# A change to a kernel

A Trainium2 kernel in raw Bass. Each change is traced through the code before it is run; then its result is given, and at the end why.

## The inputs

From the reference program:

~~~python
D_MODEL = 1024
BATCH = 1
SEQ = 512
DEPTH = 1
DEC_BATCH = 1
DEC_SEQ = 512
PAST_LEN = 128
GRID_W = 64
ROPE_THETA = 10000.0
Q_BLOCK = 128
RMS_EPS = 1e-6
GQA_HEADS = 8
GQA_KV_HEADS = 2
GQA_HEAD_DIM = 64
MLA_HEADS = 8
MLA_Q_LORA = 256
MLA_KV_LORA = 128
MLA_NOPE = 64
MLA_ROPE = 32
MLA_V = 64
D_GQA_OUT = GQA_HEADS * GQA_HEAD_DIM
D_MLA_OUT = MLA_HEADS * MLA_V
D_MIX = D_GQA_OUT + D_MLA_OUT
IN_SPLITS = (
    GQA_HEADS * GQA_HEAD_DIM,
    GQA_KV_HEADS * GQA_HEAD_DIM,
    GQA_KV_HEADS * GQA_HEAD_DIM,
    MLA_Q_LORA,
    MLA_KV_LORA,
    MLA_ROPE,
)
D_IN = sum(IN_SPLITS)
N_EXPERTS = 16
CAPACITY_FACTOR = 2
D_FF_EXPERT = 1024
kernel_name = "hybrid_gqa_mla_ec_moe_encoder"
_drawn_inputs = setup_inputs
def setup_inputs(seed: int = 0) -> dict:
    key = jax.random.key(seed)
    ks = jax.random.split(key, 24)
    f32 = jnp.float32
    def nrm(k, shape, fan_in):
        return jax.random.normal(k, shape, f32) * (fan_in ** -0.5)
    def gain(k, n):
        return 1.0 + 0.02 * jax.random.normal(k, (n,), f32)
    return {
        'x_prompt': jax.random.normal(ks[0], (BATCH, SEQ, D_MODEL), f32),
        'x_sample': jax.random.normal(ks[1], (DEC_BATCH, DEC_SEQ, D_MODEL), f32),
        'norm_attn': gain(ks[2], D_MODEL),
        'w_in': nrm(ks[3], (D_MODEL, D_IN), D_MODEL),
        'gqa_q_norm': gain(ks[4], GQA_HEAD_DIM),
        'gqa_k_norm': gain(ks[5], GQA_HEAD_DIM),
        'mla_q_a_norm': gain(ks[6], MLA_Q_LORA),
        'mla_w_uq': nrm(ks[7], (MLA_Q_LORA, MLA_HEADS * (MLA_NOPE + MLA_ROPE)), MLA_Q_LORA),
        'mla_q_nope_norm': gain(ks[8], MLA_NOPE),
        'mla_q_pe_norm': gain(ks[9], MLA_ROPE),
        'mla_kv_a_norm': gain(ks[10], MLA_KV_LORA),
        'mla_w_ukv': nrm(ks[11], (MLA_KV_LORA, MLA_HEADS * (MLA_NOPE + MLA_V)), MLA_KV_LORA),
        'mla_k_nope_norm': gain(ks[12], MLA_NOPE),
        'mla_k_pe_norm': gain(ks[13], MLA_ROPE),
        'out_norm_a': gain(ks[14], D_GQA_OUT),
        'out_norm_b': gain(ks[15], D_MLA_OUT),
        'w_o': nrm(ks[16], (D_MIX, D_MODEL), D_MIX),
        'norm_ffn': gain(ks[17], D_MODEL),
        'w_router': nrm(ks[18], (D_MODEL, N_EXPERTS), D_MODEL),
        'w_gate': nrm(ks[19], (N_EXPERTS, D_MODEL, D_FF_EXPERT), D_MODEL),
        'w_up': nrm(ks[20], (N_EXPERTS, D_MODEL, D_FF_EXPERT), D_MODEL),
        'w_down': nrm(ks[21], (N_EXPERTS, D_FF_EXPERT, D_MODEL), D_FF_EXPERT),
    }
def setup_inputs(seed=0):
    import zlib
    import numpy as np
    out = dict(_drawn_inputs(seed))
    spreads = {}
    factors = {'gqa_q_norm': 4.338,
     'gqa_k_norm': 3.893,
     'mla_q_a_norm': 3.763,
     'mla_q_nope_norm': 4.543,
     'mla_q_pe_norm': 6.606,
     'mla_k_nope_norm': 4.623,
     'mla_k_pe_norm': 7.026,
     'out_norm_a': 4.165,
     'out_norm_b': 4.308,
     'norm_ffn': 4.272}
    for name, (base, spread) in spreads.items():
        noise = np.random.default_rng([zlib.crc32(name.encode()), seed]).standard_normal(out[name].shape)
        drawn = base * np.exp(spread * noise) if base else spread * noise
        out[name] = __import__('jax').numpy.asarray(drawn.astype(out[name].dtype))
    for name, factor in factors.items():
        out[name] = (out[name] * factor).astype(out[name].dtype)
    return out
~~~

## The kernel

This version passes the check below. Parts that the changes do not touch are left out, as marked.

~~~python
from contextlib import ExitStack
import numpy as np
import concourse.bass as bass
from concourse import mybir
F32 = mybir.dt.float32
F32R = mybir.dt.float32r
U32 = mybir.dt.uint32
ALU = mybir.AluOpType
ACT = mybir.ActivationFunctionType
AX = mybir.AxisListType
P = 128
BANK = 512
EPS = 1e-6
SETS, SEQ, D = 2, 512, 1024
GRID_W, ROPE_THETA = 64, 10000.0
TS = SEQ // P
T = SETS * TS
KD = D // P
QH, KVH, HD = 8, 2, 64
MH, Q_LORA, KV_LORA, NOPE, PE_D, VD = 8, 256, 128, 64, 32, 64
QK = NOPE + PE_D
C_K = QH * HD
C_V = C_K + KVH * HD
C_CQ = C_V + KVH * HD
C_CKV = C_CQ + Q_LORA
C_KPE = C_CKV + KV_LORA
D_IN = C_KPE + PE_D
UQ = MH * QK
UKV = MH * (NOPE + VD)
KB = NOPE + PE_D + VD
HEADS = QH + MH
GROUP = QH // KVH
EXPERTS, FF = 16, 1024
CAP = 2 * SEQ // EXPERTS
CK = 4
# ... lines 36 to 39 left out
TAB = 2 * (HD + PE_D)
STATS = QH + KVH + 3
def rotary_tables():
    out = []
    for rot in (HD, PE_D):
        half = rot // 2
        inv = (ROPE_THETA ** (-np.arange(0, half, 2, dtype=np.float32) / half)).astype(np.float32)
        row = np.repeat(np.arange(SEQ // GRID_W, dtype=np.float32), GRID_W)
        col = np.tile(np.arange(GRID_W, dtype=np.float32), SEQ // GRID_W)
# ... lines 49 to 53 left out
def inverse_counts():
    a = [1 / HD] * (QH + KVH) + [1 / Q_LORA, 1 / KV_LORA, 1 / PE_D] + [1 / NOPE] * MH + [1 / PE_D] * MH
# ... lines 56 to 61 left out
    def sem(self, name):
        self.sems.append(self.nc.alloc_semaphore(f"{name}_{self.suffix}"))
        return self.sems[-1]
# ... lines 65 to 70 left out
        self.engine, self.sem, self.n = engine, sem, 0
# ... lines 72 to 76 left out
def build(nc, a, out):
# ... lines 78 to 83 left out
    with ExitStack() as ctx:
        sb = lambda name, shape, dt=F32: ctx.enter_context(nc.sbuf_tensor(name, shape, dt))
        ps = ctx.enter_context(nc.psum_tensor("ps", [P, 8, BANK], F32))
# ... lines 87 to 89 left out
        k["ident"] = sb("ident", [P, P])
        k["tab"] = sb("tab", [P, TS, TAB])
        k["gq"] = sb("gq", [P, TS, 2, HD])
        k["gk"] = sb("gk", [P, TS, 2, HD])
# ... lines 94 to 103 left out
        class Map:
            def __init__(self, at):
                self.at = at
            def __call__(self, name, shape, dt=F32):
                free = int(np.prod(shape[1:])) * 4
                t = nc.alloc_sbuf_tensor_at(name, shape, dt, offset=self.at)
                self.at += (free + 63) // 64 * 64
                return t
        rows = Map(arena)
        pj = rows("pj", [P, TS, D_IN])
        q_rows = rows("q_rows", [P, TS, MH, QK])
        kv_rows = rows("kv_rows", [P, TS, MH, KB])
        temps_at = rows.at
        stage = Map(arena)
# ... lines 118 to 120 left out
        assert stage.at <= temps_at
        tm = Map(temps_at)
# ... lines 123 to 128 left out
        temps["sq"] = tm("sq", [P, D_IN])
        temps["ra"] = tm("ra", [P, (QH + KVH) * HD])
        temps["gb"] = tm("gb", [P, TAB])
        temps["grow"] = tm("grow", [G_ROWS, P])
        temps["small"] = tm("small", [P, 128])
        weights_at = max(tm.at, temps_at + 33 * 1024 + 256)
        wm = Map(weights_at)
        w = {}
        w["whi"] = wm("whi", [P, KD, D_IN], F32R)
        w["wlo"] = wm("wlo", [P, KD, D_IN], F32R)
        w["uqhi"] = wm("uqhi", [P, 2, UQ], F32R)
# ... lines 140 to 156 stand in the diff
        wo["hi"] = om("wohi", [P, KD, D], F32R)
# ... lines 158 to 163 stand in the diff
        wo["x1"] = [om2(f"x1_{i}", [P, D]) for i in range(2)]
        wo["h2T"] = om2("h2T", [P, KD, P])
        assert om2.at <= end
        om3 = Map(temps_at)
        wo["o"] = [om3(f"o{i}", [P, D]) for i in range(2)]
        wo["x"] = [om3(f"xr{i}", [P, D]) for i in range(2)]
        wo["h2"] = [om3(f"h2_{i}", [P, D]) for i in range(2)]
        wo["gffn"] = om3("gffn", [P, D])
        wo["sq"] = om3("sqo", [P, D])
        wo["wr"] = om3("wr", [P, KD, EXPERTS])
        wo["small"] = om3("smallo", [P, 128])
        assert om3.at <= weights_at, (om3.at - weights_at)
        mm = Map(arena)
        moe = {}
        moe["raw"] = [mm(f"raw{i}", [P, CHUNK]) for i in range(RING)]
        assert mm.at <= temps_at
        mm = Map(temps_at)
        moe["hi"] = [mm(f"hi{i}", [P, CHUNK], F32R) for i in range(RING)]
        moe["lo"] = [mm(f"lo{i}", [P, CHUNK], F32R) for i in range(RING)]
# ... lines 183 to 195 left out
        assert mm.at <= end, (mm.at, end)
# ... lines 197 to 199 left out
        for s in range(SETS):
            project(nc, s, a, x_dram, k, temps, w, pj, q_rows, kv_rows, w_raw, uq_raw, ukv_raw, ps, banks, o_stored)
            attend(nc, s, a, k, att, wo, pj, q_rows, kv_rows, ps, banks, o_rows, o_stored, wo_loaded)
        route(nc, a, x_dram, k, wo, moe, ps, banks, o_rows, out_rows, h2_rows, raw_loaded, o_stored)
        experts(nc, a, k, moe, ps, banks, out, h2_dram, raw_loaded)
def project(nc, s, a, x_dram, k, tp, w, pj, q_rows, kv_rows, w_raw, uq_raw, ukv_raw, ps, banks, o_stored):
# ... lines 206 to 215 left out
    with Phase(nc, s) as phase:
        sem = phase.sem
# ... lines 218 to 231 left out
        with nc.Block() as block:
            @block.sync
            def _(sp):
                sp.dma_start(x[0][:], x_dram[TS * s]).then_inc(x_loaded[0], 16)
                if first:
                    sp.wait_ge(rows_set, 1)
                    for row, name, n in ((G_ATTN, "norm_attn", D), (G_QA, "mla_q_a_norm", Q_LORA),
                                         (G_KVA, "mla_kv_a_norm", KV_LORA), (G_OUT, "out_norm_a", C_K),
                                         (G_OUT + C_K // P, "out_norm_b", MH * VD)):
# ... lines 241 to 253 left out
            def _(pool):
                steps = Steps(pool, psteps)
                if first:
# ... lines 257 to 259 left out
                    at = 0
                    for name, n in (("gqa_q_norm", HD), ("gqa_k_norm", HD), ("mla_q_pe_norm", PE_D), ("mla_k_pe_norm", PE_D)):
                        pool.dma_start(tp["gb"][:, at:at + n], a[name].partition_broadcast(P)).then_inc(tables_loaded, 16)
                        at += n
                    steps.did(pool.memset(k["minus_half"][:], -0.5))
                    steps.did(pool.memset(k["ident"][:], 0.0))
                    steps.wait()
                    pool.affine_select(out=k["ident"][:], in_=k["ident"][:], compare_op=ALU.not_equal, fill=1.0,
                                       base=0, pattern=[[-1, P]], channel_multiplier=1).then_inc(ident_ready, 1)
                    pool.wait_ge(const_loaded, 16)
                def inverse_root(dst, src, done):
                    steps.did(pool.tensor_scalar(src, src, 1.0, EPS, ALU.mult, ALU.add))
                    steps.wait()
                    pool.tensor_tensor(dst, src, k["minus_half"][:, 0:src.shape[1]], ALU.pow).then_inc(done, 1)
                def mean(src, at):
                    steps.did(pool.tensor_tensor(src, src, k["invn"][:, at:at + src.shape[1]], ALU.mult))
                    steps.wait()
                for t in range(TS + 2):
                    if t < TS:
                        pool.wait_ge(ssx_done, t + 1)
                        steps.did(pool.tensor_scalar(ssx[:, t:t + 1], ssx[:, t:t + 1], 1.0 / D, 0.0, ALU.mult, ALU.add))
# ... lines 281 to 294 left out
            def _(pe):
                if first:
                    pe.wait_ge(ident_ready, 1)
                    pe.wait_ge(gains_loaded, 7 * 16)
                    pe.transpose(ps[:, 5, 0:G_ROWS], tp["grow"][:], k["ident"][0:G_ROWS, 0:G_ROWS]).then_inc(gt_ready, 1)
                for t in range(TS + 2):
                    if t < TS:
# ... lines 302 to 304 left out
                        for b in range(2):
                            for i in range(4):
                                c = 4 * b + i
                                last = pe.transpose(xt_ps[b][:, i * P:(i + 1) * P], x[t % 2][:, c * P:(c + 1) * P], k["ident"][:])
                            last.then_inc(xt_ready, 1)
                    if t >= 2:
# ... lines 311 to 314 left out
                        for n in range(2):
                            cols = slice(n * BANK, (n + 1) * BANK)
                            pe.matmul(u_ps[:, cols], chi[:, 2, :], w["ukvhi"][:, cols], start=True, stop=False)
                            pe.matmul(u_ps[:, cols], chi[:, 2, :], w["ukvlo"][:, cols], start=False, stop=False)
                            last = pe.matmul(u_ps[:, cols], clo[:, 2, :], w["ukvhi"][:, cols], start=False, stop=True)
                        last.then_inc(ukv_done, 1)
                    if t < TS:
                        if t:
                            pe.wait_ge(pj_done, 2 * t)
                        for c in range(KD):
# ... lines 325 to 327 left out
                            for lhs, rhs in ((xhi, "whi"), (xhi, "wlo"), (xlo, "whi")):
                                for lo, up in chunks:
                                    last = pe.matmul(pj_ps[:, lo:up], lhs[:, c, :], w[rhs][:, c, lo:up],
                                                     start=(c == 0 and rhs == "whi" and lhs is xhi),
                                                     stop=(c == KD - 1 and lhs is xlo))
                        last.then_inc(proj_done, 1)
                    if 1 <= t <= TS:
# ... lines 335 to 340 left out
                        for i in range(3):
                            last = pe.transpose(c_ps[:, i * P:(i + 1) * P], pj[:, u, C_CQ + i * P:C_CQ + (i + 1) * P], k["ident"][:])
                        last.then_inc(ct_ready, 1)
# ... lines 344 to 349 left out
                        for n in range(2):
                            dst = u_ps[:, n * BANK:n * BANK + half]
                            for i in range(2):
                                for lhs, rhs in ((chi, "uqhi"), (chi, "uqlo"), (clo, "uqhi")):
                                    last = pe.matmul(dst, lhs[:, i, :], w[rhs][:, i, n * half:(n + 1) * half],
                                                     start=(i == 0 and rhs == "uqhi" and lhs is chi), stop=(i == 1 and lhs is clo))
                        last.then_inc(uq_done, 1)
            @block.scalar
            def _(act):
                def split_weights():
                    act.wait_ge(gcol_ready, 2)
                    for i in range(KD):
                        act.wait_ge(w_loaded[i], 16)
                        act.activation(w["whi"][:, i, :], w_raw[:, i, :], ACT.Copy,
                                       scale=k["gcol"][:, G_ATTN + i:G_ATTN + i + 1]).then_inc(whi_done, 1)
                    act.wait_ge(u_loaded, 32)
                    for i in range(2):
                        act.activation(w["uqhi"][:, i, :], uq_raw[:, i, :], ACT.Copy,
                                       scale=k["gcol"][:, G_QA + i:G_QA + i + 1]).then_inc(whi_done, 1)
                    act.activation(w["ukvhi"][:], ukv_raw[:], ACT.Copy, scale=k["gcol"][:, G_KVA:G_KVA + 1]).then_inc(whi_done, 1)
                for t in range(TS + 2):
                    if t < TS:
# ... lines 372 to 376 left out
                        for b in range(2):
# ... lines 378 to 380 left out
                            act.activation(xhi[:, 4 * b:4 * b + 4, :], xt_ps[b].rearrange("p (a c) -> p a c", a=4),
                                           ACT.Copy).then_inc(xhi_done, 1)
                        if first and t == 0:
                            split_weights()
                    if t >= 2:
# ... lines 386 to 388 left out
                        act.activation(kv_rows[:, u, :, 0:NOPE], nope, ACT.Copy).then_inc(kn_done, 1)
                    if t < TS:
# ... lines 391 to 398 left out
                        act.activation(pj[:, t, :], pj_ps, ACT.Copy, scale=rx[:, t:t + 1]).then_inc(pj_done, 1)
                        act.activation(sq[:], pj_ps, ACT.Square, scale=rx[:, t:t + 1]).then_inc(pj_done, 1)
                    if 1 <= t <= TS:
# ... lines 402 to 405 left out
                        act.activation(chi[:], c_ps.rearrange("p (a c) -> p a c", a=3), ACT.Copy).then_inc(chi_done, 1)
                        act.wait_ge(uq_done, u + 1)
                        act.activation(q_rows[:, u].rearrange("p (n h) c -> p n (h c)", n=2),
                                       ps[:, 6:8, 0:half], ACT.Copy).then_inc(q_copied, 1)
            @block.vector
            def _(dve):
# ... lines 412 to 414 left out
                def rotate(rows_ap, heads, rot, tab_ap, tmp):
# ... lines 416 to 425 left out
                    return dve.tensor_tensor(rows_ap, rows_ap, tmp.rearrange("p (h c) -> p h c", h=heads), ALU.add)
                def split_weights():
                    for i in range(KD):
                        dve.wait_ge(whi_done, i + 1)
                        dve.scalar_tensor_tensor(out=w["wlo"][:, i, :], in0=w_raw[:, i, :], scalar=k["gcol"][:, G_ATTN + i:G_ATTN + i + 1],
                                                 in1=w["whi"][:, i, :].bitcast(F32), op0=ALU.mult, op1=ALU.subtract).then_inc(wlo_done, 1)
                    for i in range(2):
                        dve.wait_ge(whi_done, KD + 1 + i)
                        dve.scalar_tensor_tensor(out=w["uqlo"][:, i, :], in0=uq_raw[:, i, :], scalar=k["gcol"][:, G_QA + i:G_QA + i + 1],
                                                 in1=w["uqhi"][:, i, :].bitcast(F32), op0=ALU.mult, op1=ALU.subtract).then_inc(wlo_done, 1)
                    dve.wait_ge(whi_done, KD + 3)
                    dve.scalar_tensor_tensor(out=w["ukvlo"][:], in0=ukv_raw[:], scalar=k["gcol"][:, G_KVA:G_KVA + 1],
                                             in1=w["ukvhi"][:].bitcast(F32), op0=ALU.mult, op1=ALU.subtract).then_inc(wlo_done, 1)
                def tables():
                    dve.wait_ge(tables_loaded, 5 * 16)
                    at = 0
                    for name, rot, c0 in (("gq", HD, 0), ("gk", HD, 0), ("gqp", PE_D, 2 * HD), ("gkp", PE_D, 2 * HD)):
                        g = tp["gb"][:, at:at + rot]
                        gv = g.rearrange("p (a b q) -> p a b q", a=2, b=2)
                        at += rot
# ... lines 446 to 454 left out
                if first:
# ... lines 456 to 458 left out
                    dve.tensor_scalar(k["gcol"][:, G_QN:G_QN + 1], k["gcol"][:, G_QN:G_QN + 1], float(QK) ** -0.5, None,
                                      ALU.mult).then_inc(gcol_ready, 1)
                for t in range(TS + 2):
                    if t < TS:
                        for b in range(2):
                            dve.wait_ge(xhi_done, 2 * t + b + 1)
                            hi = xhi[:, 4 * b:4 * b + 4, :]
                            dve.tensor_tensor(xlo[:, 4 * b:4 * b + 4, :], xt_ps[b].rearrange("p (a c) -> p a c", a=4),
                                              hi.bitcast(F32), ALU.subtract).then_inc(xlo_done, 1)
# ... lines 468 to 470 left out
                    if t >= 2:
# ... lines 472 to 474 left out
                        value = u_ps.rearrange("p (h c) -> p h c", h=MH)[:, :, NOPE:NOPE + VD]
                        dve.tensor_copy(kv_rows[:, u, :, QK:KB], value).then_inc(v_done, 1)
                        kn = kv_rows[:, u, :, 0:NOPE]
# ... lines 478 to 481 left out
                        dve.tensor_reduce(ssk, tmp, AX.X, ALU.add).then_inc(stat_k, 1)
                        steps.did(dve.tensor_copy(kv_rows[:, u, :, NOPE:QK],
                                                  pj[:, u, C_KPE:D_IN].unsqueeze(1).to_broadcast([P, MH, PE_D])))
# ... lines 485 to 489 left out
                        steps.did(dve.tensor_reduce(ssb[:, 0:MH], tmp, AX.X, ALU.add))
                        steps.wait()
                        tmp2 = ra[:, 0:MH * PE_D].rearrange("p (h c) -> p h c", h=MH)
                        steps.did(dve.tensor_tensor(tmp2, q[:, :, NOPE:QK], q[:, :, NOPE:QK], ALU.mult))
                        steps.wait()
                        dve.tensor_reduce(ssb[:, MH:2 * MH], tmp2, AX.X, ALU.add).then_inc(stat_b, 1)
# ... lines 496 to 500 left out
                        steps.did(dve.tensor_tensor(q[:, :, NOPE:QK], q[:, :, NOPE:QK], broadcast(rsb[:, MH:2 * MH], MH, PE_D), ALU.mult))
                        steps.wait()
                        steps.did(rotate(q[:, :, NOPE:QK], MH, PE_D, k["gqp"][:, u], ra[:, 0:MH * PE_D]))
                        steps.wait()
                    if 1 <= t <= TS:
                        u = t - 1
                        dve.wait_ge(chi_done, u + 1)
                        dve.tensor_tensor(clo[:], c_ps.rearrange("p (a c) -> p a c", a=3), chi[:].bitcast(F32),
                                          ALU.subtract).then_inc(clo_done, 1)
                    if t < TS:
                        row = pj[:, t, :]
                        dve.wait_ge(pj_done, 2 * t + 2)
                        heads = QH + KVH
                        steps.did(dve.tensor_reduce(ssa[:, heads:heads + 1], sq[:, C_CQ:C_CKV], AX.X, ALU.add))
                        steps.did(dve.tensor_reduce(ssa[:, heads + 1:heads + 2], sq[:, C_CKV:C_KPE], AX.X, ALU.add))
                        steps.did(dve.tensor_reduce(ssa[:, heads + 2:heads + 3], sq[:, C_KPE:D_IN], AX.X, ALU.add))
                        dve.tensor_reduce(ssa[:, 0:heads], sq[:, 0:C_V].rearrange("p (h c) -> p h c", h=heads),
                                          AX.X, ALU.add).then_inc(stat_a, 1)
                        dve.wait_ge(ra_done, t + 1)
                        steps.did(dve.tensor_scalar(row[:, C_CKV:C_KPE], row[:, C_CKV:C_KPE], rsa[:, heads + 1:heads + 2], None, ALU.mult))
                        dve.tensor_scalar(row[:, C_CQ:C_CKV], row[:, C_CQ:C_CKV], rsa[:, heads:heads + 1], None, ALU.mult).then_inc(c_normed, 1)
                        steps.did(dve.tensor_scalar(row[:, C_KPE:D_IN], row[:, C_KPE:D_IN], rsa[:, heads + 2:heads + 3], None, ALU.mult))
                        qk = row[:, 0:C_V].rearrange("p (h c) -> p h c", h=heads)
                        steps.did(dve.tensor_tensor(qk, qk, broadcast(rsa[:, 0:heads], heads, HD), ALU.mult))
                        steps.wait()
                        kpe = row[:, C_KPE:D_IN].rearrange("p (h c) -> p h c", h=1)
                        steps.did(rotate(kpe, 1, PE_D, k["gkp"][:, t], ra[:, 0:PE_D]))
                        steps.wait()
                        steps.did(rotate(qk[:, 0:QH], QH, HD, k["gq"][:, t], ra[:, 0:C_K]))
                        steps.did(rotate(qk[:, QH:], KVH, HD, k["gk"][:, t], ra[:, C_K:C_V]))
# ... lines 531 to 536 stand in the diff
    qlo, klo = att["lo"]
    preps, key_of = [], {}
    for h in range(HEADS):
        if h >= QH or h % GROUP == 0:
            preps.append(("k", h))
        key_of[h] = sum(1 for kind, _ in preps if kind == "k") - 1
        preps.append(("q", h))
    prep_index = {p: n for n, p in enumerate(preps)}
# ... lines 545 to 570 stand in the diff
                    for i in range(KD // 2):
                        sp.dma_start(wo["raw"][:, 2 * i:2 * i + 2, :],
                                     a["w_o"].rearrange("(k p) n -> p k n", p=P)[:, 2 * i:2 * i + 2, :]).then_inc(wo_loaded, 16)
                sp.wait_ge(o_done, HEADS)
                sp.dma_start(o_rows[TS * s:TS * (s + 1)].rearrange("t p d -> p t d"), pj[:, :, 0:D]).then_inc(o_stored, 16)
            @block.tensor
            def _(pe):
                def prepare(kind, h):
                    n = prep_index[kind, h]
                    if n:
                        pe.wait_ge(prep_lo, n)
                    for i in range(TS):
                        if h < QH:
                            c = h * HD if kind == "q" else C_K + h // GROUP * HD
                            src, dst = pj[:, i, c:c + HD], ps[0:HD, PREP, i * P:(i + 1) * P]
                        else:
                            src = q_rows[:, i, h - QH, :] if kind == "q" else kv_rows[:, i, h - QH, 0:QK]
                            dst = ps[0:QK, PREP, i * P:(i + 1) * P]
                        last = pe.transpose(dst, src, k["ident"][:])
                    last.then_inc(prep_ready, 1)
                def scores(u):
                    h, i = units[u]
                    if i == 0:
                        pe.wait_ge(prep_lo, prep_index["q", h] + 1)
                    if u >= 3:
                        pe.wait_ge(exp_done, u - 2)
                    dst, q, kk, cols = ps[:, S_BANKS[u % 3], :], h % 2, key_of[h] % 2, slice(i * P, (i + 1) * P)
                    if h < QH:
                        pe.matmul(dst, qhi[q][:, cols], khi[kk][:], start=True, stop=False)
                        last = pe.matmul(dst, qhi[q][:, cols], klo[kk][:], start=False, stop=True)
                    else:
                        pe.matmul(dst, qhi[q][0:QK, cols], khi[kk][0:QK, :], start=True, stop=False)
                        pe.matmul(dst, qhi[q][0:QK, cols], klo[kk][0:QK, :], start=False, stop=False)
                        last = pe.matmul(dst, qlo[q][0:QK, cols], khi[kk][0:QK, :], start=False, stop=True)
                    last.then_inc(score_ready, 1)
# ... lines 606 to 641 stand in the diff
                    n = prep_index[kind, h]
                    act.wait_ge(prep_ready, n + 1)
                    if kind == "q":
                        dst = qhi[h % 2]
                        if h >= 2:
                            act.wait_ge(score_ready, TS * (h - 1))
                    else:
                        dst = khi[key_of[h] % 2]
                        if key_of[h] >= 2:
                            act.wait_ge(score_ready, TS * (h - 1))
                    src = ps[:, PREP, :]
                    if h < QH and kind == "q":
                        act.activation(dst[0:HD, :], src[0:HD, :], ACT.Copy, scale=float(HD) ** -0.5).then_inc(prep_hi, 1)
                    elif h < QH:
                        act.activation(dst[0:HD, :], src[0:HD, :], ACT.Copy)
                        act.activation(dst[HD:P, :], src[0:HD, :], ACT.Copy).then_inc(prep_hi, 1)
# ... lines 658 to 674 stand in the diff
                        i = u // 8
                        act.wait_ge(wo_loaded, 16 * (KD // 2))
                        act.activation(wo["hi"][:, i, :], wo["raw"][:, i, :], ACT.Copy,
                                       scale=k["gcol"][:, G_OUT + i:G_OUT + i + 1]).then_inc(wo_hi, 1)
            @block.vector
            def _(dve):
                def prepare(kind, h):
                    n = prep_index[kind, h]
                    dve.wait_ge(prep_hi, n + 1)
                    src = ps[:, PREP, :]
                    if h < QH and kind == "q":
                        dst = qhi[h % 2]
                        dve.scalar_tensor_tensor(out=dst[HD:P, :], in0=src[0:HD, :], scalar=float(HD) ** -0.5,
                                                 in1=dst[0:HD, :].bitcast(F32), op0=ALU.mult, op1=ALU.subtract).then_inc(prep_lo, 1)
                    elif h < QH:
                        kk = key_of[h] % 2
                        for rows in (slice(0, HD), slice(HD, P)):
                            last = dve.tensor_tensor(klo[kk][rows, :], src[0:HD, :], khi[kk][rows, :].bitcast(F32), ALU.subtract)
                        last.then_inc(prep_lo, 1)
                    else:
                        hi, lo = (qhi[h % 2], qlo[h % 2]) if kind == "q" else (khi[key_of[h] % 2], klo[key_of[h] % 2])
                        g = G_QN if kind == "q" else G_KN
                        dve.scalar_tensor_tensor(out=lo[0:QK, :], in0=src[0:QK, :], scalar=k["gcol"][0:QK, g:g + 1],
# ... lines 698 to 710 stand in the diff
                        i = u // 8
# ... lines 712 to 726 stand in the diff
    if j < 8:
        half, group, name = j // 4, j % 4 // 2, "w_gate" if j % 2 == 0 else "w_up"
        src = a[name][bass.ds(e, 1), group * CK * P:(group + 1) * CK * P, half * BANK:(half + 1) * BANK]
        src = src.rearrange("e (k p) n -> p (e k) n", p=P)
        dst = slot[:].rearrange("p (k n) -> p k n", k=CK)
    else:
        i = 2 * (j - 8)
        src = a["w_down"][bass.ds(e, 1), i * P:(i + 2) * P, :].rearrange("e (k p) n -> p (e k) n", p=P)
        dst = slot[:].rearrange("p (k n) -> p k n", k=2)
    sp.dma_start(dst, src).then_inc(raw_loaded[j % RING], 16)
def route(nc, a, x_dram, k, wo, moe, ps, banks, o_rows, out_rows, h2_rows, raw_loaded, o_stored):
# ... lines 738 to 743 left out
    OT, WO, HT, LG, AT = (0, 1), banks(2, 2), (4, 5), ps[:, 6, 0:EXPERTS], ps[0:EXPERTS, 7, 0:P]
    with Phase(nc, "m") as phase:
        sem = phase.sem
# ... lines 747 to 754 left out
        with nc.Block() as block:
# ... lines 756 to 769 left out
            def _(pool):
                steps = Steps(pool, psteps)
                def inverse_root(dst, src, n, done):
                    steps.did(pool.tensor_scalar(src, src, 1.0 / n, EPS, ALU.mult, ALU.add))
                    steps.wait()
                    pool.tensor_tensor(dst, src, k["minus_half"][:, 0:src.shape[1]], ALU.pow).then_inc(done, 1)
# ... lines 776 to 791 left out
            def _(pe):
                for t in range(T + 3):
                    if t < T:
# ... lines 795 to 797 left out
                        for b in range(2):
                            for i in range(4):
                                c = 4 * b + i
                                last = pe.transpose(ps[:, OT[b], i * P:(i + 1) * P], o[t % 2][:, c * P:(c + 1) * P], k["ident"][:])
                            last.then_inc(ot_ready, 1)
                    if 1 <= t <= T:
# ... lines 804 to 807 left out
                        for c in range(KD):
                            for lhs, rhs in ((othi[u % 2], "hi"), (othi[u % 2], "lo"), (otlo[u % 2], "hi")):
                                for n in range(2):
                                    cols = slice(n * BANK, (n + 1) * BANK)
                                    last = pe.matmul(WO[:, cols], lhs[:, c, :], wo[rhs][:, c, cols],
                                                     start=(c == 0 and rhs == "hi" and lhs is othi[u % 2]),
                                                     stop=(c == KD - 1 and lhs is otlo[u % 2]))
                        last.then_inc(wo_done, 1)
                    if t >= 3:
# ... lines 817 to 820 left out
                        pe.transpose(AT, aff, k["ident"][:]).then_inc(at_ready, 1)
                    if 2 <= t <= T + 1:
# ... lines 823 to 826 left out
                        for b in range(2):
                            for i in range(4):
                                c = 4 * b + i
                                last = pe.transpose(ps[:, HT[b], i * P:(i + 1) * P], h2[u % 2][:, c * P:(c + 1) * P], k["ident"][:])
                            last.then_inc(ht_ready, 1)
# ... lines 832 to 835 left out
                        for c in range(KD):
                            pe.wait_ge(ht_copied, 2 * u + c // 4 + 1)
                            last = pe.matmul(LG, h2T[:, c, :], wr[:, c, :], start=(c == 0), stop=(c == KD - 1))
                        last.then_inc(lg_ready, 1)
            @block.scalar
            def _(act):
                for t in range(T + 2):
                    if t < T:
# ... lines 844 to 847 left out
                        for n in range(2):
                            cols = slice(n * C_K, (n + 1) * C_K)
                            act.activation(sq[:, cols], o[t % 2][:, cols], ACT.Square, accum_out=sso[:, n:n + 1]).then_inc(sso_done, 1)
                        for b in range(2):
# ... lines 852 to 854 left out
                            act.activation(othi[t % 2][:, 4 * b:4 * b + 4, :], ps[:, OT[b], :].rearrange("p (a c) -> p a c", a=4),
                                           ACT.Copy).then_inc(othi_done, 1)
# ... lines 857 to 863 left out
                    if t >= 2:
                        u = t - 2
                        for b in range(2):
# ... lines 867 to 869 left out
                            act.activation(h2T[:, 4 * b:4 * b + 4, :], ps[:, HT[b], :].rearrange("p (a c) -> p a c", a=4),
                                           ACT.Copy).then_inc(ht_copied, 1)
# ... lines 872 to 876 left out
            def _(dve):
                steps = Steps(dve, vsteps)
                for t in range(T + 3):
                    if t < T:
                        dve.wait_ge(ro_done, t + 1)
                        for n in range(2):
                            cols = slice(n * C_K, (n + 1) * C_K)
                            dve.tensor_scalar(o[t % 2][:, cols], o[t % 2][:, cols], ro[:, n:n + 1], None, ALU.mult).then_inc(on_done, 1)
                        for b in range(2):
                            dve.wait_ge(othi_done, 2 * t + b + 1)
                            dve.tensor_tensor(otlo[t % 2][:, 4 * b:4 * b + 4, :], ps[:, OT[b], :].rearrange("p (a c) -> p a c", a=4),
                                              othi[t % 2][:, 4 * b:4 * b + 4, :].bitcast(F32), ALU.subtract).then_inc(otlo_done, 1)
                    if 1 <= t <= T:
# ... lines 890 to 895 left out
                        for n in range(2):
                            cols = slice(n * BANK, (n + 1) * BANK)
                            dve.tensor_tensor(x1[u % 2][:, cols], WO[:, cols], xr[u % 2][:, cols], ALU.add).then_inc(x1_done, 1)
# ... lines 899 to 919 left out
def top_tokens(dve, k, s, steps):
    aff = k["affT"][:, s * SEQ:(s + 1) * SEQ]
    for r in range(CAP // 8):
        cols = slice(s * CAP + 8 * r, s * CAP + 8 * r + 8)
# ... lines 924 to 929 left out
def experts(nc, a, k, moe, ps, banks, out, h2_dram, raw_loaded):
    raw, hi, lo = moe["raw"], moe["hi"], moe["lo"]
    xe, xehi, xelo, silu, h, hthi, htlo, y = (moe[n] for n in ("xe", "xehi", "xelo", "silu", "h", "hthi", "htlo", "y"))
    X, G, U, Y = (0, 1), (2, 3), (4, 5), (6, 7)
    LAST = EXPERTS - 1
    with Phase(nc, "m") as phase:
        sem = phase.sem
# ... lines 937 to 943 left out
        with nc.Block() as block:
# ... lines 945 to 960 left out
            def _(pool):
# ... lines 962 to 968 left out
                def add_rows(e):
# ... lines 970 to 973 left out
                    pool.indirect_dma_start(out, bass.IndirectOffsetOnAxis(moe["give"][:, 0:1], 0), y[:, :], None,
                                            compute_op=ALU.add).then_inc(added, 16)
# ... lines 976 to 985 left out
            def _(pe):
                def transposes(src, bank, cols, ready):
                    for i in range(4):
                        last = pe.transpose(ps[:, bank, i * P:(i + 1) * P], src[:, cols + i * P:cols + (i + 1) * P], k["ident"][:])
                    last.then_inc(ready, 1)
                def gate_up(e, j):
# ... lines 992 to 995 left out
                    for i in range(CK):
                        c = group * CK + i
                        cols = slice(i * BANK, (i + 1) * BANK)
# ... lines 999 to 1002 left out
                        for bank, w in ((G[half], g), (U[half], u)):
                            last = pe.matmul(ps[:, bank, :], xelo[:, c, :], hi[w][:, cols], start=False, stop=stop)
                            if i == CK - 1 and not (stop and bank == U[half]):
                                last.then_inc(chunk_used, 1)
                    if c == KD - 1:
                        last.then_inc(gu_done, 1)
                def down(e, j):
                    pe.wait_ge(lo_done, e * CHUNKS + j + 1)
                    w = j % RING
                    for i in range(2):
                        f = 2 * (j - 8) + i
                        for lhs, part in ((hthi, hi), (hthi, lo), (htlo, hi)):
                            for n in range(2):
                                cols = slice(i * D + n * BANK, i * D + (n + 1) * BANK)
                                last = pe.matmul(ps[:, Y[n], :], lhs[:, f, :], part[w][:, cols],
                                                 start=(f == 0 and part is hi and lhs is hthi), stop=(f == KD - 1 and lhs is htlo))
                    last.then_inc(y_ready if j == CHUNKS - 1 else chunk_used, 1)
# ... lines 1020 to 1041 left out
                pe.transpose(ps[:, Y[0], P:P + EXPERTS], moe["idxf"][:], k["ident"][0:EXPERTS, 0:EXPERTS]).then_inc(route_ready, 1)
# ... lines 1043 to 1048 left out
            def wait_used(eng, e, j):
# ... lines 1050 to 1053 left out
                if c == 3:
                    eng.wait_ge(gu_done, 2 * e + 1)
                elif c == 7:
                    eng.wait_ge(gu_done, 2 * e + 2)
                elif c == CHUNKS - 1:
                    eng.wait_ge(y_ready, e + 1)
                else:
                    n = c + 1 - (c > 3) - (c > 7)
                    eng.wait_ge(chunk_used, e * (CHUNKS - 3) + n)
            @block.scalar
            def _(act):
                def split(e, j, wait=True):
# ... lines 1066 to 1068 left out
                    act.activation(hi[j % RING][:], raw[j % RING][:], ACT.Copy).then_inc(hi_done, 1)
                def high(dst, b, ready, n, done):
                    act.wait_ge(ready, n)
                    act.activation(dst[:, 4 * b:4 * b + 4, :], ps[:, X[b], :].rearrange("p (a c) -> p a c", a=4), ACT.Copy).then_inc(done, 1)
# ... lines 1073 to 1110 left out
            def _(dve):
                steps = Steps(dve, vsteps)
                def split(e, j):
                    dve.wait_ge(hi_done, e * CHUNKS + j + 1)
                    dve.tensor_tensor(lo[j % RING][:], raw[j % RING][:], hi[j % RING][:].bitcast(F32), ALU.subtract).then_inc(lo_done, 1)
                def low(dst, part, b, ready, n, done):
                    dve.wait_ge(ready, n)
                    cols = slice(4 * b, 4 * b + 4)
                    dve.tensor_tensor(dst[:, cols, :], ps[:, X[b], :].rearrange("p (a c) -> p a c", a=4),
                                      part[:, cols, :].bitcast(F32), ALU.subtract).then_inc(done, 1)
                def product(e, half):
                    cols = slice(half * BANK, (half + 1) * BANK)
                    dve.wait_ge(silu_done, 2 * e + half + 1)
                    dve.tensor_tensor(h[:, cols], ps[:, U[half], :], silu[:, cols], ALU.mult).then_inc(h_done, 1)
# ... lines 1125 to 1148 left out
                dve.tensor_scalar(moe["idxf"][:, CAP:2 * CAP], moe["idxf"][:, CAP:2 * CAP], float(SEQ), None, ALU.add).then_inc(route_ready, 1)
# ... lines 1150 to 1178 left out
~~~

## The check

Each version is built for the chip and then run in the instruction-level simulator with its race detector on. The run must end, and the outputs must be finite and agree with the reference within bounds. A version can fail by a data race, a semaphore race, a deadlock, NaN or inf, wrong values, a read of memory that it has not written, or a refusal by the build. The simulator fills memory that was never written with NaN and refuses most reads of bytes that still belong to an earlier tile.

## Change 1, to the kernel above

~~~diff
--- before.py
+++ after.py
@@ -140,17 +140,19 @@
         w["uqlo"] = wm("uqlo", [P, 2, UQ], F32R)
         w["ukvhi"] = wm("ukvhi", [P, UKV], F32R)
         w["ukvlo"] = wm("ukvlo", [P, UKV], F32R)
-        end = nc.sbuf_usable_end
+        end = nc.sbuf_usable_end // 64 * 64
         assert wm.at <= end, (wm.at, end)
         am = Map(temps_at)
         att = {}
         att["hi"] = [[am(f"{n}hi{i}", [P, SEQ], F32R) for i in range(2)] for n in "qk"]
         att["lo"] = [[am(f"{n}lo{i}", [P, SEQ], F32R) for i in range(2)] for n in "qk"]
         att["p"] = [am(f"prob{i}", [P, SEQ]) for i in range(2)]
-        att["pt"] = [am(f"probT{i}", [P, TS, P]) for i in range(2)]
+        att["pthi"] = [am(f"probThi{i}", [P, TS, 2 * P], F32R) for i in range(2)]
         att["nmax"] = am("nmax", [P, HEADS * TS])
         att["sum"] = am("psum", [P, HEADS * TS])
         att["rsum"] = am("rsum", [P, HEADS * TS])
+        att["ot"] = am("ot", [VD, SEQ])
+        att["otv"] = am("otv", [VD, SEQ])
         assert am.at <= weights_at
         om = Map(weights_at)
         wo = {}
@@ -158,6 +160,10 @@
         wo["lo"] = om("wolo", [P, KD, D], F32R)
         wo["raw"] = om("woraw", [P, KD, D])
         assert om.at <= end
+        am = Map(om.at)
+        att["ptlo"] = [am(f"probTlo{i}", [P, TS, 2 * P], F32R) for i in range(2)]
+        att["v"] = [am(f"v{i}", [P, TS, 2, VD], F32R) for i in range(2)]
+        assert am.at <= end
         om2 = Map(om.at - KD * D * 4)
         wo["othi"] = [om2(f"othi{i}", [P, KD, P], F32R) for i in range(2)]
         wo["otlo"] = [om2(f"otlo{i}", [P, KD, P], F32R) for i in range(2)]
@@ -531,6 +537,7 @@
                         steps.wait()
 def attend(nc, s, a, k, att, wo, pj, q_rows, kv_rows, ps, banks, o_rows, o_stored, wo_loaded):
     last_set = s == SETS - 1
+    STEPS = 5
     units = [(h, i) for h in range(HEADS) for i in range(TS)]
     NU = len(units)
     qhi, khi = att["hi"]
@@ -545,26 +552,25 @@
     due = {}
     for kind, h in preps:
         due.setdefault(max(0, TS * (h - 1) + (1 if kind == "k" else 2)) if h else -1, []).append((kind, h))
-    S_BANKS, T_BANKS, O_BANKS, PREP = (0, 1, 2), (3, 4), (5, 6), 7
+    S_BANKS, T_BANKS, OT_BANK, O_BANK, PREP = (0, 1, 2), (3, 4), 5, 6, 7
+    PAIRS = NU // 2
+    pthi, ptlo, ot, otv = (att[n] for n in ("pthi", "ptlo", "ot", "otv"))
     with Phase(nc, s) as phase:
         sem = phase.sem
         prep_ready, prep_hi, prep_lo = sem("prep_ready"), sem("prep_hi"), sem("prep_lo")
         score_ready, max_done, exp_done = sem("score_ready"), sem("max_done"), sem("exp_done")
-        pt_ready, pt_act, pt_dve, pv_done = sem("pt_ready"), sem("pt_act"), sem("pt_dve"), sem("pv_done")
+        pt_ready, pthi_done, ptlo_done, pv_done = sem("pt_ready"), sem("pthi_done"), sem("ptlo_done"), sem("pv_done")
+        vhi_done, vlo_done, ot_copied, o_ready, ot_added = sem("vhi_done"), sem("vlo_done"), sem("ot_copied"), sem("o_ready"), sem("ot_added")
         rsum_done, o_done = sem("rsum_done"), sem("o_done")
         wo_hi, wo_lo = sem("wo_hi"), sem("wo_lo")
         with nc.Block() as block:
-            def wait_pt(eng, u):
-                eng.wait_ge(pt_act if u % 2 == 0 else pt_dve, u // 2 + 1)
-            def copy_pt(eng, u):
-                eng.wait_ge(pt_ready, u + 1)
-                if u >= 2:
-                    eng.wait_ge(pv_done, u - 1)
-                src = ps[:, T_BANKS[u % 2], :].rearrange("p (a c) -> p a c", a=TS)
-                if u % 2 == 0:
-                    eng.activation(att["pt"][0][:], src, ACT.Copy).then_inc(pt_act, 1)
-                else:
-                    eng.tensor_copy(att["pt"][1][:], src).then_inc(pt_dve, 1)
+            def value_of(h):
+                if h < QH:
+                    c = C_V + h // GROUP * HD
+                    return pj[:, :, c:c + HD]
+                return kv_rows[:, :, h - QH, QK:KB]
+            def pair_cols(u):
+                return slice(u % 2 * P, (u % 2 + 1) * P)
             @block.sync
             def _(sp):
                 if last_set:
@@ -606,36 +612,47 @@
                 def transpose_probs(u):
                     pe.wait_ge(exp_done, u + 1)
                     if u >= 2:
-                        wait_pt(pe, u - 2)
+                        pe.wait_ge(ptlo_done, u - 1)
                     for i in range(TS):
                         cols = slice(i * P, (i + 1) * P)
                         last = pe.transpose(ps[:, T_BANKS[u % 2], cols], att["p"][u % 2][:, cols], k["ident"][:])
                     last.then_inc(pt_ready, 1)
-                def values(u):
-                    h, qi = units[u]
-                    wait_pt(pe, u)
-                    if qi == 0 and h >= 2:
-                        pe.wait_ge(o_done, h - 1)
+                def values(m):
+                    h, qi = units[2 * m]
+                    pe.wait_ge(ptlo_done, 2 * m + 2)
+                    if qi == 0:
+                        pe.wait_ge(vlo_done, key_of[h] + 1)
+                        if h:
+                            pe.wait_ge(ot_added, h)
+                    v = att["v"][key_of[h] % 2]
+                    cols = slice(qi * P, (qi + 2) * P)
+                    for part, i in [("hi", 0)] + [("lo", i) for i in range(TS)] + [("hi", i) for i in range(1, TS)]:
+                        if part == "hi":
+                            last = pe.matmul(ps[:, OT_BANK, cols], v[:, i].rearrange("p a c -> p (a c)"), pthi[m % 2][:, i, :],
+                                             start=(i == 0), stop=(i == TS - 1))
+                        else:
+                            pe.matmul(ps[0:VD, OT_BANK, cols], v[:, i, 0, :], ptlo[m % 2][:, i, :], start=False, stop=False)
+                    last.then_inc(pv_done, 1)
+                def transpose_output(h):
+                    pe.wait_ge(ot_added, h + 1)
+                    if h:
+                        pe.wait_ge(o_done, h)
                     for i in range(TS):
-                        if h < QH:
-                            c = C_V + h // GROUP * HD
-                            v = pj[:, i, c:c + HD]
-                        else:
-                            v = kv_rows[:, i, h - QH, QK:KB]
-                        last = pe.matmul(ps[:, O_BANKS[h % 2], qi * VD:(qi + 1) * VD], att["pt"][u % 2][:, i, :], v,
-                                         start=(i == 0), stop=(i == TS - 1))
-                    last.then_inc(pv_done, 1)
+                        last = pe.transpose(ps[:, O_BANK, i * VD:(i + 1) * VD], ot[:, i * P:(i + 1) * P], k["ident"][0:VD, 0:VD])
+                    last.then_inc(o_ready, 1)
                 for kind, h in due.get(-1, []):
                     prepare(kind, h)
-                for u in range(NU + 3):
+                for u in range(NU + STEPS):
                     for kind, h in due.get(u, []):
                         prepare(kind, h)
                     if u < NU:
                         scores(u)
                     if 0 <= u - 2 < NU:
                         transpose_probs(u - 2)
-                    if u >= 3:
-                        values(u - 3)
+                    if u >= 4 and u % 2 == 0 and (u - 4) // 2 < PAIRS:
+                        values((u - 4) // 2)
+                    if u >= 7 and (u - 7) % TS == 1:
+                        transpose_output((u - 8) // TS)
             @block.scalar
             def _(act):
                 def prepare(kind, h):
@@ -658,17 +675,34 @@
                     else:
                         g = G_QN if kind == "q" else G_KN
                         act.activation(dst[0:QK, :], src[0:QK, :], ACT.Copy, scale=k["gcol"][0:QK, g:g + 1]).then_inc(prep_hi, 1)
+                def split_values(h):
+                    if key_of[h] >= 2:
+                        act.wait_ge(pv_done, TS // 2 * (h - 1))
+                    act.activation(att["v"][key_of[h] % 2][:, :, 0, :], value_of(h), ACT.Copy).then_inc(vhi_done, 1)
                 for kind, h in due.get(-1, []):
                     prepare(kind, h)
-                for u in range(NU + 2):
-                    if 0 <= u - 2 < NU and u % 2 == 0:
-                        copy_pt(act, u - 2)
+                for u in range(NU + STEPS):
+                    if 0 <= u - 2 < NU:
+                        v = u - 2
+                        act.wait_ge(pt_ready, v + 1)
+                        if v >= 4:
+                            act.wait_ge(pv_done, v // 2 - 1)
+                        act.activation(pthi[v // 2 % 2][:, :, pair_cols(v)],
+                                       ps[:, T_BANKS[v % 2], :].rearrange("p (a c) -> p a c", a=TS), ACT.Copy).then_inc(pthi_done, 1)
                     if u < NU:
                         act.wait_ge(max_done, u + 1)
                         if u >= 2:
                             act.wait_ge(pt_ready, u - 1)
                         act.activation(att["p"][u % 2][:], ps[:, S_BANKS[u % 3], :], ACT.Exp, bias=att["nmax"][:, u:u + 1],
                                        accum_out=att["sum"][:, u:u + 1]).then_inc(exp_done, 1)
+                    if u >= 7 and (u - 7) % TS == 0:
+                        h = (u - 7) // TS
+                        act.wait_ge(pv_done, TS // 2 * (h + 1))
+                        if h:
+                            act.wait_ge(ot_added, h)
+                        act.activation(otv[:], ps[VD:P, OT_BANK, :], ACT.Copy).then_inc(ot_copied, 1)
+                    if u % TS == 0 and u < NU and key_of[u // TS] != (key_of[u // TS - 1] if u else -1):
+                        split_values(u // TS)
                     for kind, h in due.get(u, []):
                         prepare(kind, h)
                     if last_set and u % 8 == 5 and u // 8 < KD:
@@ -698,13 +732,28 @@
                                                  in1=hi[0:QK, :].bitcast(F32), op0=ALU.mult, op1=ALU.subtract).then_inc(prep_lo, 1)
                 for kind, h in due.get(-1, []):
                     prepare(kind, h)
-                for u in range(NU + 3):
+                for u in range(NU + STEPS):
                     if u < NU:
                         dve.wait_ge(score_ready, u + 1)
                         dve.tensor_reduce(att["nmax"][:, u:u + 1], ps[:, S_BANKS[u % 3], :], AX.X, ALU.max,
                                           negate=True).then_inc(max_done, 1)
-                    if 0 <= u - 2 < NU and u % 2 == 1:
-                        copy_pt(dve, u - 2)
+                    if 0 <= u - 2 < NU:
+                        v = u - 2
+                        dve.wait_ge(pthi_done, v + 1)
+                        cols = pair_cols(v)
+                        dve.tensor_tensor(ptlo[v // 2 % 2][:, :, cols], ps[:, T_BANKS[v % 2], :].rearrange("p (a c) -> p a c", a=TS),
+                                          pthi[v // 2 % 2][:, :, cols].bitcast(F32), ALU.subtract).then_inc(ptlo_done, 1)
+                    if u >= 7 and (u - 7) % TS == 0:
+                        h = (u - 7) // TS
+                        dve.wait_ge(ot_copied, h + 1)
+                        if h:
+                            dve.wait_ge(o_ready, h)
+                        dve.tensor_tensor(ot[:], ps[0:VD, OT_BANK, :], otv[:], ALU.add).then_inc(ot_added, 1)
+                    if u % TS == 0 and u < NU and key_of[u // TS] != (key_of[u // TS - 1] if u else -1):
+                        h = u // TS
+                        v = att["v"][key_of[h] % 2]
+                        dve.wait_ge(vhi_done, key_of[h] + 1)
+                        dve.tensor_tensor(v[:, :, 1, :], value_of(h), v[:, :, 0, :].bitcast(F32), ALU.subtract).then_inc(vlo_done, 1)
                     for kind, h in due.get(u, []):
                         prepare(kind, h)
                     if last_set and u % 8 == 5 and u // 8 < KD:
@@ -712,15 +761,15 @@
                         dve.wait_ge(wo_hi, i + 1)
                         dve.scalar_tensor_tensor(out=wo["lo"][:, i, :], in0=wo["raw"][:, i, :], scalar=k["gcol"][:, G_OUT + i:G_OUT + i + 1],
                                                  in1=wo["hi"][:, i, :].bitcast(F32), op0=ALU.mult, op1=ALU.subtract).then_inc(wo_lo, 1)
-                    if u >= 3 and (u - 3) % TS == TS - 1:
-                        h = (u - 3) // TS
+                    if u >= 8 and (u - 8) % TS == 0:
+                        h = (u - 8) // TS
                         cols = slice(TS * h, TS * (h + 1))
                         dve.wait_ge(exp_done, TS * (h + 1))
                         dve.reciprocal(att["rsum"][:, cols], att["sum"][:, cols]).then_inc(rsum_done, 1)
+                        dve.wait_ge(o_ready, h + 1)
                         dve.wait_ge(rsum_done, h + 1)
-                        dve.wait_ge(pv_done, TS * (h + 1))
                         dve.tensor_tensor(pj[:, :, h * VD:(h + 1) * VD],
-                                          ps[:, O_BANKS[h % 2], 0:TS * VD].rearrange("p (i c) -> p i c", i=TS),
+                                          ps[:, O_BANK, 0:TS * VD].rearrange("p (i c) -> p i c", i=TS),
                                           att["rsum"][:, cols].unsqueeze(2).to_broadcast([P, TS, VD]), ALU.mult).then_inc(o_done, 1)
 def load_chunk(sp, a, moe, raw_loaded, e, j):
     slot = moe["raw"][j % RING]
~~~

### Trace

1. The diff, hunk by hunk.
 - Allocation A: `end` is rounded down to 64. `pt` (2 x 2048 B) becomes `pthi` (2 x 4096 B, F32R). `ot` and `otv` [64, 512] are added.
 - Allocation B: `ptlo` (2 x 4096 B) and `v` (2 x 2048 B) are placed at `om.at`.
 - `attend` head: `STEPS = 5`, `OT_BANK` 5, `O_BANK` 6, new semaphores, and `value_of` and `pair_cols`; `wait_pt` and `copy_pt` go.
 - PE: `values` works per pair of units with V stationary; `transpose_output` is new.
 - ACT: `split_values`, the `pthi` copy of every unit, and the `otv` copy.
 - DVE: the `ptlo` subtract, the `ot` add, the V low part, and the later normalisation.

2. Space in the temps region. The hi and lo tiles take 8 x 2048 = 16384, p 4096, pthi 8192, three [P, 64] tiles 768, ot and otv 4096. The sum is 33536. `weights_at` is at least temps_at + 33*1024 + 256 = 34048, so `assert am.at <= weights_at` holds with 512 B spare.

3. Space at the top. `om` holds 3 x 32768 = 98304 B and the new tiles 12288. Rows take 18944 + 12288 + 20480 = 51712. With 34048 for temps, that makes 196352 above `arena`. The Trainium skill gives about 208 KiB usable, 212992 B, leaving about 16640 for the constants below `arena`. Printed ones are ident 512, tab 3072, gq and gk 4096; the others and `arena` are in omitted lines. The total cannot be formed, so this remains a residual risk.

4. Do the new high tiles destroy the weights that project of set 1 still needs? `w` takes 2 x 37888 + 2 x 6144 + 2 x 4096 = 96256 B, so it ends 2048 B below `om.at`. `ptlo` and `v` lie above both `w` and `woraw`, and the `w_o` load in the last set misses them too.

5. Probability slots. ACT at v waits `pt_ready, v + 1` and, for v >= 4, `pv_done, v // 2 - 1`. At v = 4, m = 2 reuses slot 0, last read by pair 0, and the wait is 1. At v = 63, m = 31 waits 30, which is pair 29. DVE writes `ptlo` after `pthi_done, v + 1`, so it inherits that order. PE rewrites T_BANKS[u % 2] only after `ptlo_done, u - 1`, which is unit u-2, and that subtract follows ACT's read. The three engines take the bank in turn.

6. The removed `wait_pt(pe, u)` in `values` is replaced by `ptlo_done, 2 * m + 2`. For m = 0 this is 2, both halves low and, through `pthi_done`, high. Exp's reuse of `p` still waits `pt_ready, u - 1`.

7. V slots. Keys are 0 for heads 0-3, 1 for 4-7, and h-6 from head 8. `split_values` at h = 8 reuses slot 0 (last user head 3, needing pv_done 8) and waits 2*7 = 14. At h = 9, slot 1 was last used by head 7, which needs 16; it waits 16. At h = 15 it waits 28, and head 13 ends at 28. DVE's low part waits `vhi_done, key_of[h] + 1`, and PE waits `vlo_done` at the first pair of each head.

8. Is V read before it is overwritten by outputs in `pj`? GQA values are columns 640:768, overwritten by heads 10 and 11. They are split at u = 0 and u = 16; head 10 is written at DVE u = 48. Those writes follow `o_ready` and so PE's use of `v`. MLA values come from `kv_rows`, which nothing here writes.

9. Accumulation in bank 5. The order is hi 0 (start, partitions 0-127), lo 0-3 (partitions 0-63), then hi 1-3, with stop on the last. Per the Trainium skill's PSUM page, the start clears the bank's bits over the written quadrants and sets those of its columns, so the low matmuls add onto partitions 0-63 of the same 256 columns. The second pair's start clears bits for columns 0:256 as well, but that pair's sum is complete and its data stays. Partitions 0-63 hold vhi*phi + vhi*plo, and 64-127 hold vlo*phi; their sum is the wanted product.

10. Evacuation. At u = 7 + 4h ACT waits `pv_done, TS // 2 * (h + 1)` and copies partitions 64:128 to `otv`. DVE waits `ot_copied, h + 1`, then adds one PSUM and one SBUF operand, legal under the one-PSUM-input rule. ACT and DVE thus never meet in the bank, and PE's next head waits `ot_added, h`. `otv` reuse waits `ot_added, h`; `ot` reuse waits `o_ready, h`.

11. Output transposes: `ot[:, i * P:(i + 1) * P]` is [64, 128], identity 64 x 64, destination [128, 64], four slices filling 256 columns. Bank 6 reuse waits `o_done, h`; DVE reads after `o_ready, h + 1`. Nothing accumulates there, so each slice's bit clear leaves its neighbours' data intact.

12. Could the queues deadlock? PE runs values(m) at u = 2m+4. ACT at 4h+7 needs pair 2h+1, issued at PE 4h+6; that needs ptlo unit 4h+3, done at DVE 4h+5. PE at 4h+8 needs head h's `ot_added` from DVE 4h+7, which needs ACT 4h+7, which needs the transpose of unit 4h+5 at PE 4h+7. `transpose_output(h)` needs `o_done` h from DVE 4h+4, which needs `o_ready` h from the end of PE 4h+4. Each dependency points to an earlier trip or an earlier place in the same trip.

13. Split and prepare in the same trip. At u = 32 ACT's split waits pv_done 14: pair 13, PE u = 30. Prepares come later in ACT's and DVE's trips, and PE issues its own at the trip's start; q for head h is due at 4h-2 and its `score_ready` threshold 4h-4 is already issued. No cycle appears.

14. Last trips. NU + STEPS = 69, so u reaches 68: pair 31 at 66, the copy and add for head 15 at 67, its transpose and normalisation at 68. `o_done` reaches 16 for SP. The `w_o` splits at u = 5..61 remain inside the loop.

15. Operands. `v`, `pthi` and `ptlo` are F32R and written as F32R, with subtractions reading `.bitcast(F32)`, like `clo`. The stationary is 128 or 64 wide and the moving operand 256 wide. Reading partitions 64:128 into 0:64 starts on quadrant boundaries. DVE's two-SBUF-input subtract for V starts both at partition 0.

16. Weighing. No unordered access or cyclic wait is found. The riskiest new access is PE restarting bank 5 for the next head, closed by `pe.wait_ge(ot_added, h)`. What remains is the top-of-memory total in step 3, which omitted lines decide. The forecast is a pass.

Verdict before the run: it passes the check (chance of passing: 83 in 100).

### Result

The version passed the check.

## Why change 1 passed

A near version deadlocked:

~~~text
DeadlockException: Deadlock detected!
simulate(): machine quiescent with 5 timeline(s) still parked — deadlock:
  The program has branches, so an instruction said to be still to come may never run.
  Core 0: ACT is stuck at I-2946 (EventSemaphore, just before kernel.py:703): pv_done_0 (Sem117) is 32 and must be >= 34. Everything found on this core that adds to it has run; PE I-2417 (Matmult, kernel.py:631) is the last in program order.
[cut]
~~~

From that version to this one:

~~~diff
--- before.py
+++ after.py
@@ -538,5 +538,5 @@
 def attend(nc, s, a, k, att, wo, pj, q_rows, kv_rows, ps, banks, o_rows, o_stored, wo_loaded):
     last_set = s == SETS - 1
-    STEPS = 8
+    STEPS = 5
     units = [(h, i) for h in range(HEADS) for i in range(TS)]
     NU = len(units)
~~~

The pipeline drain is the fragile place. The head evacuation on ACT and DVE is guarded only by `if u >= 7 and (u - 7) % TS == 0`, with no upper bound on the head, unlike `(u - 4) // 2 < PAIRS` for the values. Only the loop bound, here `STEPS = 5`, keeps a seventeenth head out; 6 or 7 would also end before u = 71. With NU = 64 the loops end at u = 68. Head 15 is copied and added at u = 67, then transposed and normalised at u = 68. The next trip that meets the guard is u = 71.

With `STEPS = 8` the loops reach u = 71, so h = 16 and ACT meets `act.wait_ge(pv_done, TS // 2 * (h + 1))`, which is 34. The 32 pairs give one increment each, so the count stops at 32. The message states exactly this: `pv_done_0` is 32 and must be >= 34, and everything found that adds to it has run. DVE would likewise want `ot_copied` at 17. PE's transpose and DVE's normalisation would meet their guards again only at u = 72, outside both versions.

The deciding rule comes from the code and the message: a wait may not exceed the increments its producers issue.

On a chip. No chip run of this version is shown, and a pass in the simulator leaves that open.

The trace in hindsight. The forecast was right. Step 14 decided it: 69 trips, last u = 68, with head 15 copied and added at 67 and transposed at 68. It did not say that the evacuation guard lacks an upper bound, or that u = 71 would be the first bad trip; that is an omission. 

Step 3 rested on left-out lines for the constants and `arena`; the pass settles that doubt, since the space assertions held. Step 12's forward-dependency argument covers the steady trips, and the run agrees.

To carry over. When a software pipeline gains trailing trips, list every guard that can fire in them, and for any without an upper bound compare its wait at the last trip with the total increments its producers issue.
